# Start-up of the first block: conditioning row broadcast on TensorE, wake-up transposes, matmul order of the first k-tile, and the side of the taps pool

A Trainium2 kernel in Tile, reviewed for correctness before it was run.

## The reference

~~~python
import jax, jax.numpy as jnp
from jax import lax
import numpy as np
D_MODEL = 1024
BATCH = 1
SEQ = 512
DEPTH = 2
CHUNK = 128
A_HEADS = 4
A_HEAD_DIM = D_MODEL // 8
A_WIDTH = A_HEADS * A_HEAD_DIM
POOL_WINDOWS = (2, 4, 8, 16)
POOL_GROUPS = len(POOL_WINDOWS)
POOL_DIM = D_MODEL // 8
B_WIDTH = POOL_GROUPS * POOL_DIM
MIX_WIDTH = A_WIDTH + B_WIDTH
IN_WIDTH = 2 * A_WIDTH + B_WIDTH
CONV_DIM = D_MODEL
CONV_WIDTH = 31
FFN_DIM = ((8 * D_MODEL // 3 + 127) // 128) * 128
FFN_CONV_WIDTH = 3
DEEPNORM_ALPHA = (2 * DEPTH) ** 0.25
DEEPNORM_BETA = (8 * DEPTH) ** -0.25
ADA_INIT = 0.5
LN_EPS = 1e-5
N_EVEN = (DEPTH + 1) // 2
N_ODD = DEPTH // 2
kernel_name = "hybrid_sgu_pool_conformer_deepnorm_adaln"
def _layer_norm(x, g, b):
    xf = x.astype(jnp.float32)
    mu = jnp.mean(xf, axis=-1, keepdims=True)
    var = jnp.mean(jnp.square(xf - mu), axis=-1, keepdims=True)
    y = (xf - mu) * lax.rsqrt(var + LN_EPS)
    return (y * g + b).astype(x.dtype)
def _modulation(c, w, b):
    m = jax.nn.silu(c) @ w + b
    shift, scale, gate = jnp.split(m, 3, axis=-1)
    return shift[:, None, :], scale[:, None, :], gate[:, None, :]
def _depthwise_conv(x, w, b):
    ch = w.shape[1]
    y = lax.conv_general_dilated(x, w[:, None, :], window_strides=(1,), padding='SAME',
                                 dimension_numbers=('NWC', 'WIO', 'NWC'), feature_group_count=ch)
    return y + b
def _spatial_gating(u, v, ln_g, ln_b, ws, bs):
    v = _layer_norm(v, ln_g, ln_b)
    nb, s, _ = v.shape
    vh = v.reshape(nb, s // CHUNK, CHUNK, A_HEADS, A_HEAD_DIM)
    mixed = jnp.einsum('hpq,bnqhd->bnphd', ws, vh) + bs.T[None, None, :, :, None]
    return u * mixed.reshape(nb, s, A_WIDTH)
def _centred_mean_minus_self(z, window):
    s = z.shape[1]
    half = window // 2
    prefix = jnp.concatenate([jnp.zeros_like(z[:, :1]), jnp.cumsum(z, axis=1)], axis=1)
    padded = jnp.pad(prefix, ((0, 0), (half, half), (0, 0)), mode='edge')
    total = padded[:, 2 * half:2 * half + s] - padded[:, :s]
    t = jnp.arange(s)
    count = (jnp.minimum(t + half, s) - jnp.maximum(t - half, 0)).astype(jnp.float32)
    return total / count[None, :, None] - z
def _multiscale_pool(z, pool_w, pool_scale):
    nb, s, _ = z.shape
    zf = z.astype(jnp.float32).reshape(nb, s, POOL_GROUPS, POOL_DIM)
    pooled = jnp.stack([_centred_mean_minus_self(zf[:, :, g], w) for g, w in enumerate(POOL_WINDOWS)], axis=2)
    y = jnp.einsum('bsgc,gcd->bsgd', pooled.astype(z.dtype), pool_w)
    return y.reshape(nb, s, B_WIDTH) * pool_scale
def _sgu_pool_mixer(h, w_in, sgu_ln_g, sgu_ln_b, ws, bs, pool_w, pool_scale, w_out):
    proj = h @ w_in
    u_a = jax.nn.gelu(proj[..., :A_WIDTH])
    v_a = jax.nn.gelu(proj[..., A_WIDTH:2 * A_WIDTH])
    z_b = proj[..., 2 * A_WIDTH:]
    out_a = _spatial_gating(u_a, v_a, sgu_ln_g, sgu_ln_b, ws, bs)
    out_b = _multiscale_pool(z_b, pool_w, pool_scale)
    return jnp.concatenate([out_a, out_b], axis=-1) @ w_out
def _conformer_conv(h, w_in, dw, dw_b, ln_g, ln_b, w_out):
    a, g = jnp.split(h @ w_in, 2, axis=-1)
    z = a * jax.nn.sigmoid(g)
    z = _depthwise_conv(z, dw, dw_b)
    z = jax.nn.silu(_layer_norm(z, ln_g, ln_b))
    return z @ w_out
def _conv_ffn(h, w_up, dw, dw_b, w_down):
    z = _depthwise_conv(h @ w_up, dw, dw_b)
    g, v = jnp.split(z, 2, axis=-1)
    return (jax.nn.gelu(g) * v) @ w_down
def setup_inputs(seed: int = 0) -> dict:
    key = jax.random.key(seed)
    ks = jax.random.split(key, 32)
    def nrm(k, shape, scale):
        return scale * jax.random.normal(k, shape, jnp.float32)
    d = D_MODEL
    return {
        "x": nrm(ks[0], (BATCH, SEQ, d), 1.0),
        "c": nrm(ks[1], (BATCH, d), 1.0),
        "mix_ada_w": nrm(ks[2], (DEPTH, d, 3 * d), ADA_INIT * d ** -0.5),
        "mix_ada_b": nrm(ks[3], (DEPTH, 3 * d), 0.01),
        "mix_ln_g": 1.0 + nrm(ks[4], (DEPTH, d), 0.02),
        "mix_ln_b": nrm(ks[5], (DEPTH, d), 0.01),
        "ab_w_in": nrm(ks[6], (N_EVEN, d, IN_WIDTH), d ** -0.5),
        "ab_sgu_ln_g": 1.0 + nrm(ks[7], (N_EVEN, A_WIDTH), 0.02),
        "ab_sgu_ln_b": nrm(ks[8], (N_EVEN, A_WIDTH), 0.01),
        "ab_ws": nrm(ks[9], (N_EVEN, A_HEADS, CHUNK, CHUNK), CHUNK ** -0.5),
        "ab_bs": 1.0 + nrm(ks[10], (N_EVEN, A_HEADS, CHUNK), 0.02),
        "ab_pool_w": nrm(ks[11], (N_EVEN, POOL_GROUPS, POOL_DIM, POOL_DIM), POOL_DIM ** -0.5),
        "ab_pool_scale": 1.0 + nrm(ks[12], (N_EVEN, B_WIDTH), 0.1),
        "ab_w_out": nrm(ks[13], (N_EVEN, MIX_WIDTH, d), DEEPNORM_BETA * MIX_WIDTH ** -0.5),
        "cv_w_in": nrm(ks[14], (N_ODD, d, 2 * CONV_DIM), d ** -0.5),
        "cv_dw": nrm(ks[15], (N_ODD, CONV_WIDTH, CONV_DIM), CONV_WIDTH ** -0.5),
        "cv_dw_b": nrm(ks[16], (N_ODD, CONV_DIM), 0.01),
        "cv_ln_g": 1.0 + nrm(ks[17], (N_ODD, CONV_DIM), 0.02),
        "cv_ln_b": nrm(ks[18], (N_ODD, CONV_DIM), 0.01),
        "cv_w_out": nrm(ks[19], (N_ODD, CONV_DIM, d), DEEPNORM_BETA * CONV_DIM ** -0.5),
        "ffn_ada_w": nrm(ks[20], (DEPTH, d, 3 * d), ADA_INIT * d ** -0.5),
        "ffn_ada_b": nrm(ks[21], (DEPTH, 3 * d), 0.01),
        "ffn_w_up": nrm(ks[22], (DEPTH, d, 2 * FFN_DIM), d ** -0.5),
        "ffn_dw": nrm(ks[23], (DEPTH, FFN_CONV_WIDTH, 2 * FFN_DIM), FFN_CONV_WIDTH ** -0.5),
        "ffn_dw_b": nrm(ks[24], (DEPTH, 2 * FFN_DIM), 0.01),
        "ffn_w_down": nrm(ks[25], (DEPTH, FFN_DIM, d), DEEPNORM_BETA * FFN_DIM ** -0.5),
        "ffn_ln_g": 1.0 + nrm(ks[26], (DEPTH, d), 0.02),
        "ffn_ln_b": nrm(ks[27], (DEPTH, d), 0.01),
    }
def reference(x, c, mix_ada_w, mix_ada_b, mix_ln_g, mix_ln_b,
              ab_w_in, ab_sgu_ln_g, ab_sgu_ln_b, ab_ws, ab_bs, ab_pool_w, ab_pool_scale, ab_w_out,
              cv_w_in, cv_dw, cv_dw_b, cv_ln_g, cv_ln_b, cv_w_out,
              ffn_ada_w, ffn_ada_b, ffn_w_up, ffn_dw, ffn_dw_b, ffn_w_down, ffn_ln_g, ffn_ln_b):
    for i in range(DEPTH):
        j = i // 2
        shift, scale, gate = _modulation(c, mix_ada_w[i], mix_ada_b[i])
        h = x * (1.0 + scale) + shift
        if i % 2 == 0:
            y = _sgu_pool_mixer(h, ab_w_in[j], ab_sgu_ln_g[j], ab_sgu_ln_b[j], ab_ws[j], ab_bs[j],
                                ab_pool_w[j], ab_pool_scale[j], ab_w_out[j])
        else:
            y = _conformer_conv(h, cv_w_in[j], cv_dw[j], cv_dw_b[j], cv_ln_g[j], cv_ln_b[j], cv_w_out[j])
        x = _layer_norm(DEEPNORM_ALPHA * x + (1.0 + gate) * y, mix_ln_g[i], mix_ln_b[i])
        shift, scale, gate = _modulation(c, ffn_ada_w[i], ffn_ada_b[i])
        h = x * (1.0 + scale) + shift
        y = _conv_ffn(h, ffn_w_up[i], ffn_dw[i], ffn_dw_b[i], ffn_w_down[i])
        x = _layer_norm(DEEPNORM_ALPHA * x + (1.0 + gate) * y, ffn_ln_g[i], ffn_ln_b[i])
    return x
_first_inputs = setup_inputs
def setup_inputs(seed=0):
    import zlib
    import numpy as np
    out = dict(_first_inputs(seed))
    spreads = {}
    factors = {'mix_ada_b': 7.772,
     'mix_ln_b': 3.621,
     'ab_sgu_ln_g': 8.0,
     'ab_sgu_ln_b': 8.0,
     'ab_bs': 8.0,
     'cv_dw_b': 8.0,
     'cv_ln_g': 8.0,
     'cv_ln_b': 8.0,
     'ffn_ada_b': 6.557,
     'ffn_dw_b': 8.0,
     'ffn_ln_b': 3.896}
    for name, (base, spread) in spreads.items():
        noise = np.random.default_rng([zlib.crc32(name.encode()), seed]).standard_normal(out[name].shape)
        drawn = base * np.exp(spread * noise) if base else spread * noise
        out[name] = __import__('jax').numpy.asarray(drawn.astype(out[name].dtype))
    for name, factor in factors.items():
        out[name] = (out[name] * factor).astype(out[name].dtype)
    return out
_narrow_inputs = setup_inputs
def setup_inputs(seed=0):
    out = dict(_narrow_inputs(seed))
    wider = {'ab_sgu_ln_g': 4.65,
     'ab_sgu_ln_b': 10.3,
     'ab_bs': 4.61,
     'ab_pool_scale': 5.76,
     'cv_ln_g': 3.52,
     'cv_ln_b': 7.0}
    for name, times in wider.items():
        mean = out[name].mean()
        out[name] = (mean + times * (out[name] - mean)).astype(out[name].dtype)
    return out
_drawn_inputs = setup_inputs
def setup_inputs(seed=0):
    import zlib
    import numpy as np
    out = dict(_drawn_inputs(seed))
    spreads = {}
    factors = {}
    for name, (base, spread) in spreads.items():
        noise = np.random.default_rng([zlib.crc32(name.encode()), seed]).standard_normal(out[name].shape)
        drawn = base * np.exp(spread * noise) if base else spread * noise
        out[name] = __import__('jax').numpy.asarray(drawn.astype(out[name].dtype))
    for name, factor in factors.items():
        out[name] = (out[name] * factor).astype(out[name].dtype)
    return out
~~~

## The kernel before

This version passed the check below.

Parts that the change does not touch are left out, as marked.

~~~python
from contextlib import ExitStack
import concourse.bass as bass
import concourse.tile as tile
from concourse import mybir
from concourse.masks import make_identity
F32 = mybir.dt.float32
F32R = mybir.dt.float32r
AF = mybir.ActivationFunctionType
ALU = mybir.AluOpType
P = 128
D = 1024
S = 512
KD = D // P
ST = S // P
FF = 2816
NF = FF // P
SPLIT = 12
ALPHA = 4.0 ** 0.25
EPS = 1e-5
TAPS = 31
HALO = TAPS // 2
WINDOWS = (2, 4, 8, 16)
PADW = 8
CONV = (
    ((0, 12),), ((0, 31),), ((0, 0),), ((0, 0),), ((0, 17),), ((0, 17), (0, 20),), ((31, 0), (31, 0),), ((31, 0), (0, 8),),
)
CONV_END = (0, 2, 1, 3, 6, 4, 5, 7)
V_TAPS, G_TAPS, D_TAPS = 14, 9, 10
V_STEP, G_STEP, T_STEP = 4, 4, 1
PRODS = 4
G_FILL, X_FILL, T_FILL = 6, 3, 21
X_MID, X_LATE = 0, 1
BACK = 5
LAST = 2
WAKE = 24
ORDER = mybir.DependencyInfo(mybir.DependencyClass.NoSync, mybir.DependencyReason.DATA)
_COLS = {}
def _col_layout():
    at = 0
    for name, n in (
        ("ada_b", 4 * 24), ("ln_g", 3 * 8), ("ln_b", 3 * 8), ("ffn_dw", 2 * 3 * 44), ("ffn_dw_b", 2 * 44),
        ("pool_scale", 4), ("cv_dw", TAPS * 8), ("cv_dw_b", 8), ("cv_ln_g", 8), ("cv_ln_b", 8),
        ("sgu_g", 4), ("sgu_b", 4),
    ):
        _COLS[name] = (at, n)
        at += n
    return at
NCOL = _col_layout()
TW = S + 2 * PADW * 2
TAIL = 6
class _Flag:
    on = False
class _Engine:
    def __init__(self, engine, pin, flag):
        self.engine, self.pin, self.flag = engine, pin, flag
    def __getattr__(self, name):
        def call(*args, **kw):
            ins = getattr(self.engine, name)(*args, **kw)
            return self.pin(ins) if self.flag.on else ins
        return call
def body(ctx, tc, a):
    nc = tc.nc
    const = ctx.enter_context(tc.tile_pool(name="const", bufs=1))
    wp = ctx.enter_context(tc.tile_pool(name="wp", bufs=1))
    hp = ctx.enter_context(tc.tile_pool(name="hp", bufs=1))
    xp = ctx.enter_context(tc.tile_pool(name="xp", bufs=1, side="right"))
    tp = ctx.enter_context(tc.tile_pool(name="tmp", bufs=9, side="right"))
    sm = ctx.enter_context(tc.tile_pool(name="small", bufs=4, side="right"))
    pp = ctx.enter_context(tc.tile_pool(name="ps", bufs=8, space=bass.MemoryType.PSUM))
    def psum():
        return pp.tile([P, 512], F32, name="ps")
    def tmp(n=512, dtype=F32):
        return tp.tile([P, TW], dtype, name="t")[:, 0:n]
    in_order = _Flag()
    pin = tc.keep_in_program_order
    pool_order = _Flag()
    T, V, A, Q = (_Engine(e, pin, in_order) for e in (nc.tensor, nc.vector, nc.scalar, nc.sync))
    G = _Engine(nc.gpsimd, pin, pool_order)
    def behind(ins, other):
        if other is not None:
            tc.add_manual_dep(ins.ins, other.ins.name, ORDER, reason="issue order")
        return ins
    def fetch(dst, src):
        pin(Q.dma_start(dst, src))
    mhalf = const.tile([P, 1], F32, name="mhalf")
    G.memset(mhalf, -0.5)
    warm = const.tile([P, 1], F32, name="warm")
    A.activation(warm, mhalf, AF.Silu)
    cb = const.tile([P, D], F32, name="cb")
    fetch(cb, a["c"].partition_broadcast(P))
    cols = const.tile([P, NCOL], F32, name="cols")
    A.activation(cb, cb, AF.Silu)
    ident = const.tile([P, P], F32, name="ident")
    make_identity(nc, ident)
    ones = const.tile([P, P], F32, name="ones")
    G.memset(ones, 1.0)
    def col(name, i, n=1):
        at, _ = _COLS[name]
        return cols[:, at + i : at + i + n]
    def load(src):
        w = xp.tile([P, 1024], F32, name="w", bufs=4)
        Q.dma_start(w, src)
        return w
    def split(src, after=None):
        return parts(load(src), after)
    def parts(w, after=None, eng=None, low_after=None, at=slice(0, 1024)):
        hi = wp.tile([P, 1024], F32R, name="whi", bufs=7)[:, at]
        lo = wp.tile([P, 1024], F32R, name="wlo", bufs=7)[:, at]
        w = w[:, at]
        if eng is None:
            behind(A.copy(hi, w), after)
        else:
            eng.tensor_copy(hi, w)
        behind(V.tensor_tensor(lo, w, hi.bitcast(F32), ALU.subtract), low_after)
        return hi, lo
    def ready(w, after=None):
        return w if isinstance(w, tuple) else split(w, after)
    dp = ctx.enter_context(tc.tile_pool(name="dram", bufs=1, space=bass.MemoryType.DRAM))
    kept = {}
    def keep(key, pair, n=1024):
        kept[key] = [dp.tile([P, 1024], F32, name=f"{part}_{'_'.join(map(str, key))}") for part in ("keephi", "keeplo")]
        for d, v in zip(kept[key], pair):
            Q.dma_start(d[:, 0:n], v[:, 0:n].bitcast(F32))
    def recall(key, n=1024):
        pair = tuple(wp.tile([P, 1024], F32R, name=name, bufs=7) for name in ("whi", "wlo"))
        for v, d in zip(pair, kept[key]):
            Q.dma_start(v[:, 0:n].bitcast(F32), d[:, 0:n])
        return pair
    def mm3(ps, lhs, rhs, start, stop, in_order=False):
        (lh, ll), (rh, rl) = lhs, rhs
        first = T.matmul(ps, lh, rh, start=start, stop=False)
        if in_order is True:
            pin(first)
        elif in_order:
            behind(first, in_order)
        T.matmul(ps, lh, rl, start=False, stop=False)
        T.matmul(ps, ll, rh, start=False, stop=stop)
    mods = [const.tile([P, 24], F32, name=f"mod{i}") for i in range(4)]
    def ada_dot(i, j, w, after=None):
        behind(V.tensor_tensor_reduce(w, w, cb, 1.0, 0.0, ALU.mult, ALU.add, mods[i][:, j : j + 1]), after)
    def ada_tile(i, j, after=None):
        ada_dot(i, j, load(a["ada"][i, j]), after)
    def ada_bias(i, j, n=1):
        V.tensor_tensor(mods[i][:, j : j + n], mods[i][:, j : j + n], col("ada_b", 24 * i + j, n), ALU.add)
    def gate_column(i):
        g = sm.tile([P, 8], F32, name="gcol")
        V.tensor_scalar(g, mods[i][:, 16:24], 1.0, 1.0 / ALPHA, ALU.add, ALU.mult)
        return g
    def gate_bcast(g):
        out = xp.tile([P, D], F32, name="gate", bufs=1)
        for h in range(2):
            ps = psum()
            for k in range(4):
                one = g[:, 4 * h + k : 4 * h + k + 1]
                T.transpose(ps[:, k * P : (k + 1) * P], one.broadcast_to([P, P]), ident)
            A.copy(out[:, h * 512 : (h + 1) * 512], ps)
        return out
    def affine(i, ln):
        ga = sm.tile([P, 8], F32, name="ga")
        be = sm.tile([P, 8], F32, name="be")
# ... lines 161 to 165 left out
    x = [xp.tile([P, D], F32, name=f"x{s}") for s in range(ST)]
    def rstd_of(mv, eps):
        rs = sm.tile([P, 1], F32, name="rs")
# ... lines 169 to 171 left out
    def accumulate(s, d, ps, gate, eng):
        cs = slice(d * 512, (d + 1) * 512)
        t = tmp()
        V.tensor_tensor(t, ps, gate[:, cs], ALU.mult)
        eng.tensor_tensor(x[s][:, cs], x[s][:, cs], t, ALU.add)
    def ln_rows(ln, d, new=tmp):
        out = []
        for n in ("lng_rows", "lnb_rows"):
            t = new()
            tc.keep_in_program_order(A.dma_start(t, a[n][ln : ln + 1, d * 512 : (d + 1) * 512].partition_broadcast(P)))
            out.append(t)
        return out
    def new_h():
        return (hp.tile([P, KD, S], F32R, name="hhi", bufs=1), hp.tile([P, KD, S], F32R, name="hlo", bufs=1))
    def stats_half(s, d, st):
        V.bn_stats(st[:, 6 * d : 6 * d + 6], x[s][:, d * 512 : (d + 1) * 512])
    def stats(s, st):
        mv = sm.tile([P, 2], F32, name="mv")
        pin(V.bn_aggr(mv, st))
        rs = sm.tile([P, 1], F32, name="rs")
# ... lines 192 to 194 left out
    def to_psum(s):
        pss = []
        for g in range(2):
            ps = psum()
            for k in range(4):
                pin(T.transpose(ps[:, k * P : (k + 1) * P], x[s][:, (4 * g + k) * P : (4 * g + k + 1) * P], ident))
            pss.append(ps)
        return pss
    def modulate(s, pss, AB, h):
        ga, be = AB
        ss = slice(s * P, (s + 1) * P)
        ts = []
        for g in range(2):
            t = tmp()
            for k in range(4):
                kk = 4 * g + k
                o, i_ = t[:, k * P : (k + 1) * P], pss[g][:, k * P : (k + 1) * P]
                pin(A.activation(o, i_, AF.Identity, bias=be[:, kk : kk + 1], scale=ga[:, kk : kk + 1]))
            t = t.rearrange("p (k c) -> p k c", k=4)
            last = pin(A.copy(h[0][:, 4 * g : 4 * g + 4, ss], t))
            ts.append(t)
        return ts, last
    def low(s, ts, h):
        ss = slice(s * P, (s + 1) * P)
        for g in range(2):
            hi, lo = (v[:, 4 * g : 4 * g + 4, ss] for v in h)
# ... lines 221 to 226 left out
    def act_hi(ap_, t):
        hi = ap_.tile([P, S], F32R, name="ahi")
        A.copy(hi, t)
        return ap_, t, hi
    def act_lo(part):
        ap_, t, hi = part
        lo = ap_.tile([P, S], F32R, name="alo")
        V.tensor_tensor(lo, t, hi.bitcast(F32), ALU.subtract)
        return hi, lo
    def split_act(ap_, t):
        return act_lo(act_hi(ap_, t))
    def sl(pair, *idx):
        return tuple(v[idx] for v in pair)
    def out_one(ps, acts, w, k, s, nk, in_order=False, c0=0):
        n = ps.shape[-1]
        at = (k % 2) * 512 + c0
        act = acts[k]
        if isinstance(act, list):
            act, s = act[s // 2], s % 2
        mm3(ps, sl(act, slice(None), slice(s * P, (s + 1) * P)), sl(w, slice(None), slice(at, at + n)), k == 0, k == nk - 1, in_order)
    def out_half(acts, wsrc, d, gate, before=None, side=None):
        pss = [psum() for _ in range(ST)]
        nk = 2 * len(wsrc)
        for kp in range(nk // 2):
            w = ready(wsrc[kp])
            if side:
                side()
            for k in (2 * kp, 2 * kp + 1):
                if before:
# ... lines 256 to 260 left out
    def out_last(acts, wsrc, tail, ahead, cut=False, begun=0):
        sts = [sm.tile([P, 12], F32, name="st") for _ in range(begun, ST - cut)]
        for s in range(begun, ST - cut):
            stats_half(s, 0, sts[s - begun])
        if cut:
            sts.append(sm.tile([P, 24], F32, name="stc"))
            for c in range(2):
                V.bn_stats(sts[-1][:, 6 * c : 6 * c + 6], x[ST - 1][:, c * 256 : (c + 1) * 256])
        pss = [psum() for _ in range(begun, ST)]
        nk = len(acts)
        head = 0 if begun else nk - tail
        for kp in range(head // 2):
            w = ready(wsrc[kp])
# ... lines 274 to 278 left out
        for s in range(ST):
# ... lines 280 to 283 left out
            if cut and s == ST - 1:
                ps = ps[:, 0:256], psum()[:, 0:256]
                for c in range(2):
                    for k in range(nk):
                        out_one(ps[c], acts, ws[k // 2], k, s, nk, k == 0, c * 256)
            else:
                for k in range(head, nk):
                    out_one(ps, acts, ws[k // 2], k, s, nk, k == head)
            yield s, ps, sts[s - begun]
    def take(s, ps, st, gate):
        parts = ps if isinstance(ps, tuple) else (ps,)
        n = 512 // len(parts)
        for i, ps in enumerate(parts):
            t = tmp(n)
            cs = slice(512 + i * n, 512 + (i + 1) * n)
            at = 6 * (len(parts) + i)
            pin(V.tensor_tensor(t, ps, gate[:, cs], ALU.mult))
# ... lines 301 to 307 left out
    def to_next(acts, wsrc, gate, AB, srcs, begun=0):
# ... lines 309 to 311 left out
        def ahead():
            ws.extend(ready(s_) for s_ in srcs[: 3 if begun else 4])
        for s, ps, st in out_last(acts, wsrc, TAIL, ahead, begun=begun):
            if prev is not None:
# ... lines 316 to 326 left out
        ws.extend(ready(s_) for s_ in srcs[len(ws) :])
        pss = [psum() for _ in range(n)]
        for c0, c1 in ((0, 256), (256, 512)):
            for f in range(n):
                w = tuple(v.rearrange("p (k m) -> p k m", k=KD) for v in ws[f])
                for k in range(KD):
                    mm3(pss[f][:, c0:c1], sl(w, slice(None), k), sl(h, slice(None), k, slice(c0, c1)), k == 0, k == KD - 1)
                if c0 == 0 and f == 1:
                    pt = to_psum(prev)
# ... lines 336 to 338 left out
    def proj_tiles(h, srcs, after=None):
        out = []
        for s_ in srcs:
            w = tuple(v.rearrange("p (k m) -> p k m", k=KD) for v in ready(s_, after))
            ps = psum()
            for k in range(KD):
                mm3(ps, sl(w, slice(None), k), sl(h, slice(None), k), k == 0, k == KD - 1)
            out.append(ps)
        return out
    def conv3(l, f, ps):
        at = l * 132
        acc = tmp()
        A.activation(acc, ps, AF.Identity, bias=col("ffn_dw_b", l * 44 + f), scale=col("ffn_dw", at + 44 + f))
        V.scalar_tensor_tensor(acc[:, 1:S], ps[:, 0 : S - 1], col("ffn_dw", at + f), acc[:, 1:S], ALU.mult, ALU.add)
        V.scalar_tensor_tensor(acc[:, 0 : S - 1], ps[:, 1:S], col("ffn_dw", at + 88 + f), acc[:, 0 : S - 1], ALU.mult, ALU.add)
        return acc
    def ffn(ap_, l, h, ps4, last, mod_i, side, side_out=None):
        def pair(i, pg, pv):
            g = conv3(l, i, pg)
            v = conv3(l, NF + i, pv)
            gl = tmp()
            A.activation(gl, g, AF.Gelu_apprx_tanh)
            V.tensor_tensor(gl, gl, v, ALU.mult)
            return split_act(ap_, gl)
        w = a["ffn_up"]
        acts = []
        for i in range(NF):
            pg, pv = ps4[2 * i : 2 * i + 2] if i < 2 else proj_tiles(h, [w[l, 2 * i], w[l, 2 * i + 1]], last[0] if i < 5 else None)
            acts.append(pair(i, pg, pv))
            side(i)
            if i == 10:
                gate = gate_bcast(gate_column(mod_i))
            if i == SPLIT - 1:
                for d in range(2):
                    out_half(acts, [a["ffn_downA"][l, d, kp] for kp in range(SPLIT // 2)], d, gate, side=side_out)
                acts = []
        out_half(acts, [a["ffn_downB"][l, 0, kp] for kp in range((NF - SPLIT) // 2)], 0, gate, side=side_out)
        return acts, gate
    h = new_h()
    in_order.on = pool_order.on = True
    with tc.tile_pool(name="l0", bufs=1) as l0, tc.tile_pool(name="l0a", bufs=8) as ap_:
        vn = l0.tile([P, ST, 512], F32, name="vn")
        extra = l0.tile([P, D], F32, name="extra")
        bsb = l0.tile([P, 4, P], F32, name="bsb")
        wsT = l0.tile([P, 4, P], F32, name="wsT")
        pw = l0.tile([P, 4, P], F32, name="pw")
        w_in, wz, w_out = a["ab_in"], a["ab_inz"], a["ab_out"]
        band = l0.tile([P, 4, P + 4 * PADW], F32, name="band")
        sc1 = sm.tile([P, 8], F32, name="sc1")
        def project(k, w, xT):
            sck = sm.tile([P, 1], F32, name="sck")
            V.tensor_tensor(sck, mods[0][:, 8 + k : 9 + k], sc1[:, k : k + 1], ALU.add)
            ada_bias(0, k)
            if k:
                w = parts(w)
            A.activation(xT, xT, AF.Identity, bias=mods[0][:, k : k + 1], scale=sck)
            A.copy(h[0][:, k], xT)
            if not k:
                w = parts(w, eng=V)
            V.tensor_tensor(h[1][:, k], xT, h[0][:, k].bitcast(F32), ALU.subtract)
            hk = sl(h, slice(None), k)
            for s in range(ST):
                mm3(vps[s], sl(hk, slice(None), slice(s * P, (s + 1) * P)), sl(w, slice(None), slice(512, 1024)), k == 0, k == KD - 1)
            for f in range(4):
                mm3(ups[f], sl(w, slice(None), slice(f * P, (f + 1) * P)), hk, k == 0, k == KD - 1)
        fetch(cols[:, 0:96], a["cols"][:, 0:96])
        V.tensor_scalar_add(sc1, col("ada_b", 8, 8), 1.0)
        wake = psum()
        for _ in range(WAKE):
            T.transpose(wake[:, 0:P], cb[:, 0:P], ident)
        vps = [psum() for _ in range(ST)]
        ups = [psum() for _ in range(4)]
        for k in range(KD):
            if k:
                w = load(w_in[k])
            for j in (8 + k, k):
                stage = x[(2 * k + (j < 8)) % 4]
                fetch(stage, a["ada"][0, j])
                ada_dot(0, j, stage)
            xT = tmp()
            fetch(xT, a["xT"][k])
            if k == 0:
                w = load(w_in[k])
            project(k, w, xT)
        A.activation(warm, mhalf, AF.Gelu_apprx_tanh)
        wzs = [split(wz[0])]
        fetch(wsT, a["wsT"])
        wzs.append(split(wz[1]))
        fetch(cols[:, 96:], a["cols"][:, 96:])
        fetch(bsb, a["bs"].partition_broadcast(P))
        def gate_load(*js):
            for j in js:
                fetch(x[j % 4], a["ada"][0, j])
        def gate_dot(*js):
            for j in js:
                ada_dot(0, j, x[j % 4])
        stages = [vn[:, 0:2].rearrange("p a b -> p (a b)"), vn[:, 2:4].rearrange("p a b -> p (a b)"), extra]
        def place(j):
            return stages[j % 7]
        def mod_load(*js):
            for j in js:
                fetch(place(j), a["ada"][1, j])
        def mod_dot(*js):
            for j in js:
                ada_dot(1, j, place(j))
        for s in range(ST):
            A.activation(vn[:, s], vps[s], AF.Gelu_apprx_tanh)
        us = []
        for f in range(4):
            u = tmp()
            A.activation(u, ups[f], AF.Gelu_apprx_tanh)
            us.append(u)
        py = psum()
        for hd in range(4):
            T.matmul(py[:, hd * P : (hd + 1) * P], ones, wsT[:, hd], start=True, stop=True)
        zps = [psum() for _ in range(ST)]
        def z_one(kp, k, s):
            mm3(zps[s], sl(h, slice(None), k, slice(s * P, (s + 1) * P)),
                sl(wzs[kp], slice(None), slice((k % 2) * 512, (k % 2 + 1) * 512)), k == 0, k == KD - 1)
        def z_proj(kp):
            for k in (2 * kp, 2 * kp + 1):
# ... lines 460 to 471 left out
        for s in range(ST):
            st = sm.tile([P, 6], F32, name="stv")
            mv = sm.tile([P, 2], F32, name="mv")
# ... lines 475 to 478 left out
        for s, (mv, rs) in enumerate(mvs):
            nm = sm.tile([P, 1], F32, name="nm")
# ... lines 481 to 488 left out
        for hd in range(4):
            ps = psum()
            for n_ in range(ST):
                T.matmul(ps[:, n_ * P : (n_ + 1) * P], vn[:, n_, hd * P : (hd + 1) * P], wsT[:, hd], start=True, stop=True)
            mixed.append(ps)
        acts = [None] * 8
        def sgu_gate(hd):
# ... lines 496 to 498 left out
            V.tensor_tensor(t, ps, t, ALU.mult)
            return act_hi(ap_, t)
        gate_dot(18, 19)
        gate_load(22, 23)
        fetch(band, a["band"])
        fetch(pw, a["pool_w"])
        wo[0] = parts(wo[0])
        mod_dot(2)
# ... lines 507 to 513 left out
        wo.append(load(w_out[0, 3]))
        fetch(x[0], a["x"][0])
        acts[0], acts[1] = (act_lo(q) for q in p)
        p = [sgu_gate(2), sgu_gate(3)]
        gate_dot(22, 23)
        fetch(x[1], a["x"][1])
        ada_bias(0, 16, 8)
        g0 = gate_column(0)
# ... lines 522 to 524 left out
        for s in range(ST):
            for k in (6, 7):
                z_one(3, k, s)
            z = tmp()
            A.copy(z, zps[s])
            zr.append(z)
        def pool_mean(g):
            ps = psum()
            gs = slice(g * P, (g + 1) * P)
            wide = P + 2 * PADW
            for s in range(ST):
                b0 = s * P - PADW
                c0, c1 = max(b0, 0), min((s + 1) * P + PADW, S)
                for c, e in ((c0, c0 + 2 * PADW), (c0 + 2 * PADW, c1)) if s else ((c0, c1),):
                    T.matmul(ps[:, c:e], zr[s][:, gs], band[:, g, c - b0 : e - b0], start=s == 0, stop=False)
            for side, s, at in ((0, 0, 0), (1, ST - 1, S - PADW)):
                m = wide + side * PADW
                T.matmul(ps[:, at : at + PADW], zr[s][:, gs], band[:, g, m : m + PADW], start=False, stop=side == 1)
            t = tmp()
            A.copy(t, ps)
            return t
        def pool_mix(g, z):
            ps = psum()
            T.matmul(ps, pw[:, g], z, start=True, stop=True)
            t = tmp()
            A.mul(t, ps, col("pool_scale", g))
            return act_hi(ap_, t)
        stage = hp.tile([P, 4, D], F32, name="hlo", bufs=1)
        stages.extend(stage[:, i] for i in range(4))
        pss = [psum() for _ in range(ST)]
        def out0(*ks):
            for k in ks:
# ... lines 557 to 566 left out
        m3, m2 = pool_mean(3), pool_mean(2)
        fetch(x[2], a["x"][2])
        wl = [load(w_out[1, 0])]
        mod_dot(3, 4)
# ... lines 571 to 585 left out
        mod_dot(10, 11)
        fetch(x[3], a["x"][3])
        wl[1] = parts(wl[1])
        wl.append(load(w_out[1, 3]))
# ... lines 590 to 606 left out
        for s in range(ST):
            accumulate(s, 0, pss[s], gate, G)
        in_order.on = pool_order.on = False
        h, ps4, last = to_next(order, wl, gate, ga_be, [*up, a["ffn_up"][0, 2], a["ffn_up"][0, 3]])
    todo = [(1, j) for j in range(16, 24)] + [(2, j) for j in range(24)] + [(3, j) for j in range(24)]
    gb = {}
    def deferred(ln, i):
        if i in (2, 5):
            gb[0] = ln_rows(ln, i // 3)
        if i in (3, 4, 6, 7):
            for s in ((0, 1) if i in (3, 6) else (2, 3)):
                finish_x(s, (i - 3) // 3, gb[0])
    first = last[1]
    todo_d = [(i, g) for i, tile_ in enumerate(CONV) for g in range((max(pe for pe, _ in tile_) + 7) // 8)]
    todo_w = [("cv_in", j) for j in range(4, 16)] + [("cv_out", d, kp) for kp in range(4) for d in range(2)]
    taps = col("cv_dw", 0, TAPS * KD)
    def diagonal(i, g):
        n = min(max(pe for pe, _ in CONV[i]) - 8 * g, 8)
        pair = tuple(wp.tile([P, 1024], F32R, name=name, bufs=7) for name in ("whi", "wlo"))
        for j in range(n):
            at = i * TAPS + 8 * g + j
            for v, t in zip(pair, (taps_hi, taps_lo)):
                G.tensor_scalar(v[:, j * P : (j + 1) * P], ident, t[:, at : at + 1].bitcast(F32), 0.0, ALU.mult, ALU.add)
        keep(("diag", i, g), pair, n * P)
    def ahead0():
        if todo_w:
            key = todo_w.pop(0)
            src = a[key[0]]
            for n in key[1:]:
                src = src[n]
            keep(key, split(src))
    def side0(i):
        deferred(0, i)
        if i == 2:
            A.copy(taps_hi, taps)
            V.tensor_tensor(taps_lo, taps, taps_hi.bitcast(F32), ALU.subtract)
        if i >= 9 and todo_d:
            diagonal(*todo_d.pop(0))
        if i in (13, 15, 17):
            ahead0()
        for _ in range(3 if i >= 2 else 0):
            if todo:
                m, j = todo.pop(0)
                ada_tile(m, j, first)
                if j == 23:
                    ada_bias(m, *((16, 8) if m == 1 else (0, 24)))
    with tc.tile_pool(name="taps", bufs=1) as tp_, tc.tile_pool(name="f0", bufs=12) as ap_:
        taps_hi = tp_.tile([P, TAPS * KD], F32R, name="taphi")
        taps_lo = tp_.tile([P, TAPS * KD], F32R, name="taplo")
        acts, gate = ffn(ap_, 0, h, ps4, last, 1, side0, ahead0)
        h, ps4, last = to_next(acts, [a["ffn_downB"][0, 1, kp] for kp in range((NF - SPLIT) // 2)], gate, affine(2, 1), [a["cv_in"][j] for j in range(4)])
    with tc.tile_pool(name="l1", bufs=1) as l1, tc.tile_pool(name="l1a", bufs=25) as ap_:
        def buf(n=S, dtype=F32):
            return ap_.tile([P, TW], dtype, name="a")[:, 0:n]
        cvs = [buf() for _ in range(KD)]
        now, later = ([[], [], []] for _ in range(2))
        second = buf()
        prods, nth = [buf() for _ in range(PRODS)], [0]
        todo_d, joins = [], ([], [])
        last_v = [None]
        pool_order.on = True
        def tap(i, j):
            return col("cv_dw", i * TAPS + j)
        def conv_v(i, z, dst, js, cs, alone):
            sums = [acc[:, cs] for acc in accs[: 2 if len(js) > 5 else 1]]
            for n, j in enumerate(js):
                zj = z[:, j + cs.start : j + cs.stop]
                ps = sums[n % len(sums)]
                if n == 0 and alone:
                    op = V.tensor_scalar(ps, zj, tap(i, j), col("cv_dw_b", i), ALU.mult, ALU.add)
                elif n < len(sums):
                    op = V.tensor_scalar_mul(ps, zj, tap(i, j))
                else:
                    op = V.scalar_tensor_tensor(dst[:, cs] if n == len(js) - 1 else ps, zj, tap(i, j), ps, ALU.mult, ALU.add)
                if cs.start and not n:
                    behind(op, last_v[0])
                last_v[0] = op
                yield
            if len(sums) > 1:
                last_v[0] = V.tensor_tensor(dst[:, cs], sums[len(js) % 2], dst[:, cs], ALU.add)
        def conv_g(i, z, js, cs):
            sums = [cvs[i][:, cs], second[:, cs]][: 2 if len(js) > 3 else 1]
            for n, j in enumerate(js):
                zj = z[:, j + cs.start : j + cs.stop]
                o = sums[n % len(sums)]
                if n == 0:
                    A.activation(o, zj, AF.Identity, bias=col("cv_dw_b", i), scale=tap(i, j))
                elif n < len(sums):
                    A.mul(o, zj, tap(i, j))
                else:
                    t = prods[nth[0] % len(prods)][:, cs]
                    nth[0] += 1
# ... lines 699 to 703 left out
        def diagonals(i, out, n):
            for j in range(n):
                if j % 8 == 0:
                    group = recall(("diag", i, j // 8), min(n - j, 8) * P)
                out.append(sl(group, slice(None), slice(j % 8 * P, j % 8 * P + P)))
                yield
        def conv_t(i, zh, zl, diag, cs, n):
            ps = psum()[:, cs]
            for j in range(n):
                while len(diag) <= j:
                    advance(todo_d, 1)
                at = slice(j + cs.start, j + cs.stop)
                mm3(ps, diag[j], (zh[:, at], zl[:, at]), j == 0, j == n - 1, cs.start > 0)
                yield
            A.activation(cvs[i][:, cs], ps, AF.Identity, bias=col("cv_dw_b", i))
        def advance(jobs, n):
            while n and jobs:
                if next(jobs[0][1], jobs) is jobs:
                    jobs.pop(0)
                else:
                    n -= 1
        def glu(i, pa, pg):
            sig = tmp()
            sigmoid = A.activation(sig, pg, AF.Sigmoid)
            if i == KD - 1:
                behind(A.activation(warm, mhalf, AF.Silu), sigmoid)
            z = buf(S + 2 * HALO)
            G.memset(z[:, 0:HALO], 0.0)
# ... lines 732 to 734 left out
            if most:
                zh, zl = buf(S + 2 * HALO, F32R), buf(S + 2 * HALO, F32R)
                A.copy(zh, z)
                V.tensor_tensor(zl, z, zh.bitcast(F32), ALU.subtract)
                diag = []
                todo_d.append((i, diagonals(i, diag, most)))
            width = S // len(CONV[i])
            own = None
            for when, (pe, mine) in enumerate(CONV[i]):
                cs = slice(when * width, (when + 1) * width)
                jobs = (now, later)[when]
                if pe:
# ... lines 747 to 750 left out
                if first < TAPS:
                    if own is None:
                        own = buf() if any(map(sum, CONV[i])) else cvs[i]
                    jobs[0].append((i, conv_v(i, z, own if first else cvs[i], range(first, TAPS), cs, not first)))
                    if first:
                        joins[when].append((i, own, cs))
        def join(when, tiles):
            for i, acc, cs in [j for j in joins[when] if j[0] in tiles]:
                V.tensor_tensor(cvs[i][:, cs], acc[:, cs], cvs[i][:, cs], ALU.add)
            joins[when][:] = [j for j in joins[when] if j[0] not in tiles]
        accs = [psum() for _ in range(2)]
        nxt = [recall(("cv_in", j)) for j in (4, 5)]
        for i in range(KD):
            if i < 2:
                pa, pg = ps4[2 * i], ps4[2 * i + 1]
            else:
                pa, pg = proj_tiles(h, nxt)
                if i == 4:
# ... lines 769 to 776 left out
        st = sm.tile([P, ST, 24], F32, name="st4", bufs=1)
        mv = sm.tile([P, ST, 2], F32, name="mv4", bufs=1)
        rs = sm.tile([P, ST], F32, name="rs4", bufs=1)
        nm = sm.tile([P, ST], F32, name="nm4", bufs=1)
        rows = {}
        def by_rows(hf, n, chunks):
            per = KD // chunks
            for c in n:
                for s in (2 * hf, 2 * hf + 1):
                    g, k0 = c * per // 4, c * per % 4
                    if (g, s) not in rows:
                        rows[g, s] = psum()
                    for k in range(k0, k0 + per):
                        t = T.transpose(rows[g, s][:, k * P : (k + 1) * P], cvs[CONV_END[4 * g + k]][:, s * P : (s + 1) * P], ident)
                        if hf:
                            pin(t)
                    V.bn_stats(st[:, s, 6 * c : 6 * c + 6], rows[g, s][:, k0 * P : (k0 + per) * P])
        def normalise(hf):
            ss = (2 * hf, 2 * hf + 1)
            two = slice(2 * hf, 2 * hf + 2)
            for s in ss:
                V.bn_aggr(mv[:, s], st[:, s, 0 : 12 if hf else 24])
            V.tensor_scalar_add(rs[:, two], mv[:, two, 1], EPS)
            G.tensor_tensor(rs[:, two], rs[:, two], mhalf.broadcast_to([P, 2]), ALU.pow)
            V.scalar_tensor_tensor(nm[:, two], mv[:, two, 0], -1.0, rs[:, two], ALU.mult, ALU.mult)
            for s in ss:
                n0, n1 = tmp(), tmp()
                V.tensor_scalar(n0, rows[0, s], mv[:, s, 0:1], rs[:, s : s + 1], ALU.subtract, ALU.mult)
                A.activation(n1, rows[1, s], AF.Identity, bias=nm[:, s : s + 1], scale=rs[:, s : s + 1])
# ... lines 806 to 808 left out
        def back(n, hf):
            if n >= KD:
                return
            k = CONV_END[n]
            ps = psum()[:, 0:256]
            for e in range(2):
                pin(T.transpose(ps[:, e * P : (e + 1) * P], rows[n // 4, 2 * hf + e][:, (n % 4) * P : (n % 4 + 1) * P], ident))
            t = tmp(256)
            soft = A.activation(t, ps, AF.Silu, bias=col("cv_ln_b", k), scale=col("cv_ln_g", k))
            if n % 2 == 0:
                pairs[hf] = buf(S, F32R), buf(S, F32R)
            hi, lo = sl(pairs[hf], slice(None), slice((n % 2) * 256, (n % 2 + 1) * 256))
            V.tensor_copy(hi, t)
            V.tensor_tensor(lo, t, hi.bitcast(F32), ALU.subtract)
# ... lines 823 to 851 left out
        wo = [[("cv_out", d, kp) for kp in range(4)] for d in range(2)]
        acc0 = [psum() for _ in range(2)]
        def out(acc, d, hf, k, es=(0, 1)):
            if len(wo[d][k // 2]) == 3:
                wo[d][k // 2] = recall(wo[d][k // 2])
            for e in es:
                out_one(acc[e], acts, wo[d][k // 2], k, 2 * hf + e, KD, True)
        for k in range(KD):
            back(k + BACK, 0)
# ... lines 861 to 864 left out
        join(1, CONV_END)
        acc1 = [psum() for _ in range(2)]
        by_rows(1, (0,), 2)
        finish(X_MID)
# ... lines 869 to 877 left out
        finish(8, V, last_v[0])
        acc0 = [psum() for _ in range(2)]
        for n in range(BACK):
            back(n, 1)
        for k in range(KD):
            back(k + BACK, 1)
            out(acc0, 0, 1, k)
            if k == LAST:
                for s in range(2):
                    for kk in (6, 7):
                        out(acc1, 1, 0, kk, (s,))
                    st_ = sm.tile([P, 12], F32, name="st")
# ... lines 890 to 893 left out
        h, ps4, last = to_next(acts, wo[1], gate, affine(3, 2), [a["ffn_up"][1, j] for j in range(4)], 2)
    pool_order.on = False
    def side1(i):
        deferred(2, i)
        if i == NF - 1:
            gb[0] = ln_rows(3, 0), ln_rows(3, 1)
    with tc.tile_pool(name="f1", bufs=12) as ap_:
        acts, gate = ffn(ap_, 1, h, ps4, last, 3, side1)
        for s, ps, st in out_last(acts, [a["ffn_downB"][1, 1, kp] for kp in range((NF - SPLIT) // 2)], NF - SPLIT, lambda: None, True):
            mv, rs = take(s, ps, st, gate)
            for d in range(2):
# ... lines 905 to 908 left out
def _bands():
    import numpy as np
    out = np.zeros((P, 4, P + 4 * PADW), np.float32)
    t, o = np.arange(P)[:, None], np.arange(-PADW, P + PADW)[None, :]
    for g, wd in enumerate(WINDOWS):
        h = wd // 2
        inside = (t >= o - h) & (t < o + h)
# ... lines 916 to 918 left out
        out[:, g, 0:m] = inside / wd - (t == o)
        for e, (n, cs) in enumerate(((first, slice(PADW, 2 * PADW)), (last, slice(P, P + PADW)))):
            out[:, g, m + e * PADW : m + (e + 1) * PADW] = (inside[:, cs] * (1.0 / n[:, cs] - 1.0 / wd))
    return out
# ... lines 923 to 978 left out
def kernel(**inputs):
# ... lines 980 to 983 left out
    a = {n: nc.dram_tensor(f"in_{n}", v.shape, mybir.dt.from_np(v.dtype), kind="ExternalInput").ap() for n, v in arrays.items()}
    a["out"] = nc.dram_tensor("out_y", (ST, P, D), F32, kind="ExternalOutput").ap()
# ... lines 986 to 990 left out
~~~

## The change

The start of the kernel is shortened. Instead of fetching `c` replicated over 128 partitions and applying Silu to the whole tile, it fetches two half rows onto one partition, applies Silu there, and broadcasts them into `cb` with a K=1 matmul against `ones`. The TensorE wake-up transposes now read `ident`, so they can begin before `c` arrives. For the first k-tile, all hi×hi products are issued first and the products that need the low parts follow, so TensorE does not wait for the splits. The small `taps` pool moves to the right-hand side of SBUF.

~~~diff
--- before.py
+++ after.py
@@ -31,9 +31,9 @@
 G_FILL, X_FILL, T_FILL = 6, 3, 21
 X_MID, X_LATE = 0, 1
 BACK = 5
 LAST = 2
-WAKE = 24
+WAKE = 6, 24
 ORDER = mybir.DependencyInfo(mybir.DependencyClass.NoSync, mybir.DependencyReason.DATA)
 _COLS = {}
 def _col_layout():
     at = 0
@@ -86,11 +86,12 @@
     G.memset(mhalf, -0.5)
     warm = const.tile([P, 1], F32, name="warm")
     A.activation(warm, mhalf, AF.Silu)
     cb = const.tile([P, D], F32, name="cb")
-    fetch(cb, a["c"].partition_broadcast(P))
+    crow = [tmp()[0:1] for _ in range(2)]
+    for d in range(2):
+        fetch(crow[d], a["c"][:, d * 512 : (d + 1) * 512])
     cols = const.tile([P, NCOL], F32, name="cols")
-    A.activation(cb, cb, AF.Silu)
     ident = const.tile([P, P], F32, name="ident")
     make_identity(nc, ident)
     ones = const.tile([P, P], F32, name="ones")
     G.memset(ones, 1.0)
@@ -396,17 +397,33 @@
             if not k:
                 w = parts(w, eng=V)
             V.tensor_tensor(h[1][:, k], xT, h[0][:, k].bitcast(F32), ALU.subtract)
             hk = sl(h, slice(None), k)
-            for s in range(ST):
-                mm3(vps[s], sl(hk, slice(None), slice(s * P, (s + 1) * P)), sl(w, slice(None), slice(512, 1024)), k == 0, k == KD - 1)
-            for f in range(4):
-                mm3(ups[f], sl(w, slice(None), slice(f * P, (f + 1) * P)), hk, k == 0, k == KD - 1)
+            ops = [(vps[s], sl(hk, slice(None), slice(s * P, (s + 1) * P)), sl(w, slice(None), slice(512, 1024))) for s in range(ST)]
+            ops += [(ups[f], sl(w, slice(None), slice(f * P, (f + 1) * P)), hk) for f in range(4)]
+            if k:
+                for ps, l_, r_ in ops:
+                    mm3(ps, l_, r_, False, k == KD - 1)
+                return
+            for ps, l_, r_ in ops:
+                T.matmul(ps, l_[0], r_[0], start=True, stop=False)
+            for part in range(2):
+                for n, (ps, l_, r_) in enumerate(ops):
+                    h_low = part if n >= ST else 1 - part
+                    T.matmul(ps, l_[h_low], r_[1 - h_low], start=False, stop=False)
         fetch(cols[:, 0:96], a["cols"][:, 0:96])
         V.tensor_scalar_add(sc1, col("ada_b", 8, 8), 1.0)
         wake = psum()
-        for _ in range(WAKE):
-            T.transpose(wake[:, 0:P], cb[:, 0:P], ident)
+        for _ in range(WAKE[0]):
+            T.transpose(wake[:, 0:P], ident, ident)
+        for d in range(2):
+            A.activation(crow[d], crow[d], AF.Silu)
+        for d in range(2):
+            ps = psum()
+            T.matmul(ps, ones[0:1], crow[d], start=True, stop=True)
+            (V.tensor_copy if d else A.copy)(cb[:, d * 512 : (d + 1) * 512], ps)
+        for _ in range(WAKE[1]):
+            T.transpose(wake[:, 0:P], ident, ident)
         vps = [psum() for _ in range(ST)]
         ups = [psum() for _ in range(4)]
         for k in range(KD):
             if k:
@@ -649,9 +666,9 @@
                 m, j = todo.pop(0)
                 ada_tile(m, j, first)
                 if j == 23:
                     ada_bias(m, *((16, 8) if m == 1 else (0, 24)))
-    with tc.tile_pool(name="taps", bufs=1) as tp_, tc.tile_pool(name="f0", bufs=12) as ap_:
+    with tc.tile_pool(name="taps", bufs=1, side="right") as tp_, tc.tile_pool(name="f0", bufs=12) as ap_:
         taps_hi = tp_.tile([P, TAPS * KD], F32R, name="taphi")
         taps_lo = tp_.tile([P, TAPS * KD], F32R, name="taplo")
         acts, gate = ffn(ap_, 0, h, ps4, last, 1, side0, ahead0)
         h, ps4, last = to_next(acts, [a["ffn_downB"][0, 1, kp] for kp in range((NF - SPLIT) // 2)], gate, affine(2, 1), [a["cv_in"][j] for j in range(4)])
~~~

## The check

The check is the build for the chip, then a run in the instruction-level simulator with its race detector on. The run must end, and the outputs must be finite and agree with the reference within bounds. The ways it can end:

A. it passes
B. a data race: two accesses to the same memory (SBUF, PSUM or DRAM) that nothing orders, a PSUM bank conflict among them
C. a semaphore race: a wait that different increments can meet, or an increment or clear that is not ordered with a wait and can change what the wait sees
D. deadlock or hang: instructions wait on each other for ever, whether the build finds the cycle, the simulator stops, or the run times out
E. NaN or inf turns up in an output or on the way
F. wrong values: finite, but they differ from the reference by more than the check allows
G. a read of memory that was never written or still holds another tile's data, or an access out of bounds
H. the build refuses the kernel: no space, an operand or instruction that the hardware rules do not allow, or a check of the builder such as low-precision accumulation
I. the chip stops the program with an error

## The review, before the run

**PSUM slots at the start.** All these tiles share tag `ps` with 8 slots. First writes come in the order `wake`, two broadcast tiles, `vps[0..3]`, `ups[0..3]`, which makes 11 tiles. The first eight fill the slots up to `ups[0]`. `ups[1..3]` then need the slots of `wake` and the two broadcast tiles.

The last accessors of those three are the 24 later transposes, `A.copy` and `V.tensor_copy`. All precede the first projection matmul in code, and `in_order.on` is already True, so each engine keeps that order. None of the three waits on anything from `project`, so there is no slot cycle. The old code also reused the `wake` bank, with 9 tiles for 8 slots.

**Bank conflicts.** Each tile is `[P, 512]` F32, exactly one bank. While ScalarE and VectorE drain the broadcast tiles, TensorE writes `wake`, which is a different bank. Reuse by `ups` waits for the tile releases.

**`crow`.** The two tiles come from tag `t` (9 slots), defined before this point. They are written by pinned fetches, rewritten in place by `A.activation(crow[d], crow[d], AF.Silu)`, and last read by the matmul. Only partition 0 is written and only partition 0 is read. The slots free before later temporaries press on the pool.

**Broadcast matmul.** `ones[0:1]` is [1, 128] and `crow[d]` is [1, 512]. Both start at partition 0 and both are F32. The output is 1.0·silu(c) on all 128 partitions, 512 columns, with start and stop set. The two copies fill columns 0–511 and 512–1023, so `cb` is fully written. `ada_dot` reads all of `cb` and therefore depends on both copies.

**Engine order.** On VectorE the sequence is `sc1`, the `cb` half, then the dots. On ScalarE it is two Silus, then the copy. On TensorE it is 6 transposes, 2 matmuls, 24 transposes, then the projections. Nothing upstream waits on something later. `wake` is never read, so its unwritten columns do not matter.

**First k-tile products.** The first loop gives hi×hi with `start=True` on eight separate banks.
- Part 0: for `vps`, `h_low = 1` gives h_lo·w_hi. For `ups`, `h_low = 0` gives w_hi·h_lo.
- Part 1: for `vps`, `h_low = 0` gives h_hi·w_lo. For `ups`, `h_low = 1` gives w_lo·h_hi.

Each bank gets exactly the three products of `mm3`, once each. A start flag clears bits over its own bank only, as the Trainium skill's "PSUM — Partial Sum Buffer" page states, so eight open groups in eight banks do not disturb each other. Those groups already stayed open across k before.

For k > 0, `mm3(..., False, k == KD - 1)` keeps accumulating and stops at k = 7. The early `return` skips nothing else, since the matmuls end the function.

**Taps pool.** `taps_hi` and `taps_lo` take 2 × 992 bytes. Moving them to the right stack keeps the total while `f0` is live: 12 × 4096 + 1984 = 51136 bytes per partition. That is below the 25 × 2176 = 54400 of `l1a`, which opens after taps closes. No new space is needed.

At the `l1` stage SBUF is nearly full, so the upper `l1a` slots probably cover the old taps bytes. The scheduler must order GpSimd's reads in `diagonal` before writes from a pool on the other side. It had to order the same reads against `l1` when taps sat on the left.

**Shape of `c`.** `a["c"][:, ...]` needs a (1, 1024) tensor. The host preparation is not shown. The reference supplies (1, 1024), and `ln_rows` already applies `partition_broadcast` to a one-row 2-D slice, so that shape suits the old line too. A flattened `c` would fail at build.

**Numerics.** Multiplying by 1.0 should preserve F32 values, and only the summation order of one k-tile changes.

**Least trusted place.** The hidden shape of `a["c"]`, then the cross-side reuse of the taps bytes.

Chances: A 87%, B 3%, C 1%, D 2%, E 1%, F 1%, G 1%, H 4%, I 0%.

Forecast: A.

## The result

The version passed the check. It also gave the right result on a Trainium2 chip.

## Which parts matter

Each of these was run through the same check:

- the change without its part at lines 400 to 403 (from `for s in range(ST):`) of the kernel before: passed the check
- the change without its part at lines 653 to 653 (from `with tc.tile_pool(name="taps", bufs=1) as tp_, tc.tile_pool(name="f0",`) of the kernel before: passed the check

## Why

**Start-up PSUM slots.** The tag `ps` has 8 slots, and each `[P, 512]` F32 tile fills one bank. First writes come in the order `wake`, two broadcast tiles, `vps[0..3]`, `ups[0..3]`: 11 tiles, so `ups[1..3]` must take over released slots. The three tiles released first are last touched by `T.transpose(wake[:, 0:P], ident, ident)` and by the two copies `(V.tensor_copy if d else A.copy)(cb[:, d * 512 : (d + 1) * 512], ps)`. All stand before the first projection in code, and `in_order.on` is already True. None of them needs a result of `project`, so no cycle forms. A slip that gave one of these tiles a reader after the projections would keep its slot from `ups`, and the slot chain could then close on itself (not run).

**The broadcast into `cb`.** `crow[d]` is fetched, passed through Silu in place and read by `T.matmul(ps, ones[0:1], crow[d], start=True, stop=True)`. Tracked dependencies order fetch, Silu, matmul and copy. One row of ones times one row of values puts the same value on all 128 partitions. The two 512-column halves cover all 1024 columns before `ada_dot` reads `cb`. Using `ones` instead of `ones[0:1]` would make the contraction lengths disagree. Widening both operands to 128 partitions would read 127 that were never written (not run).

**First k-tile.** Eight banks get a hi×hi product with `start=True`. Then `T.matmul(ps, l_[h_low], r_[1 - h_low], start=False, stop=False)` runs with `h_low` 0 once and 1 once for every entry of `ops`. That is exactly the three products of `mm3`. Writing `r_[h_low]` would add lo×lo and a second hi×hi, giving finite wrong values. A `start=True` in the second loop would discard the earlier products. The Trainium skill's "PSUM — Partial Sum Buffer" page says a start clears the bits of its own bank in the quadrants it writes, so eight open groups in eight banks do not harm each other. For later k, `mm3(ps, l_, r_, False, k == KD - 1)` only adds.

**Taps pool.** The two tiles take 2 × 992 = 1984 bytes per partition. With `f0` at 49152 bytes the sum is the same on either side, 51136, and stays below the 54400 of `l1a`. The peak does not move.

**What the runs decide.** Restoring the old matmul order passes, and restoring the old side of the taps pool passes. Each of these two parts is therefore compatible with the rest but not needed for the pass. The `crow` broadcast is in all three runs of the new code, so it passes with both other parts in place and with either one of them restored alone. The accepted slice `a["c"][:, d * 512 : (d + 1) * 512]` also settles that `c` is not flattened.

**Not settled.** Apart from the version before, which lacks the whole change, no run removes the broadcast part or both other parts at once. Whether a later pool takes over the bytes of `taps_hi` and `taps_lo` is not shown. No timing is shown, so the saving at start-up is unknown.

## On a chip

The version also gave the right result on a Trainium2 chip, so accumulation in the eight open banks and the one-row broadcast held there. That is one reported result; whether every engine timing leaves the orderings intact rests on the code's dependencies and the race detector, not on repeated chip runs.

## The review in hindsight

The forecast was right. The deciding step was to expand `h_low` for both kinds of bank and both values of `part`, and to find the three products of `mm3` once each. The count of 11 tiles against 8 slots, with the early releases named, answered the deadlock question for the PSUM slots at the start. The space sum of 51136 against 54400 answered the space question of the pool move.

The place trusted least, the hidden shape of `a["c"]`, was a fair reservation because the host preparation is left out; the pass removed it.

The taps paragraph is thinly argued rather than wrong. It says SBUF is "nearly full" and that `l1a` slots "probably cover" the old bytes without adding up the pools, though the printed tiles of that stage, 209592 bytes per partition before `small`, bear out "nearly full". It also says the reads were earlier ordered against `l1`, while the printed tiles of that stage come from `l1a`. The conclusion did not depend on this: reuse after a pool closes must be ordered on either side, and the runs with both sides pass.

## What to carry to other kernels

When the products of a split-precision matmul are reordered, write out the operand pairs for each bank and check that each pair occurs once and, where a group has its bank to itself, that the group's first write carries the start flag and its later writes do not. When short-lived PSUM tiles are added ahead of long accumulations, count first writes against slots and check that the last accesses to the early tiles need nothing from the later ones. When a broadcast moves from DMA to a one-row matmul, check that both operands are cut to the partitions actually written and that the copies cover the whole destination.
